# A change to a kernel

A Trainium2 kernel in raw Bass. Each change is traced through the code before it is run; then its result is given, and at the end why.

## The inputs

From the reference program:

~~~python
D_MODEL = 1024
BATCH = 1
SEQ = 256
DEPTH = 1
DEC_BATCH = 8
DEC_SEQ = 1
PAST_LEN = 1024
PAGE_SIZE = 128
HEAD_DIM = 64
A_HEADS = 8
A_KV_HEADS = 2
IDX_HEADS = 8
IDX_DIM = 64
IDX_TOPK = 256
B_HEADS = 8
B_KV_HEADS = 2
MOBA_BLOCK = 256
MOBA_TOPK = 3
D_FF = 2816
CONV_W = 3
ROPE_THETA = 10000.0
EPS = 1e-6
DSA_Q_BLOCK = 128
MOBA_Q_BLOCK = 16
NEG = -1e30
A_W = A_HEADS * HEAD_DIM
A_KV_W = A_KV_HEADS * HEAD_DIM
B_W = B_HEADS * HEAD_DIM
B_KV_W = B_KV_HEADS * HEAD_DIM
SPLITS = (A_W, A_KV_W, A_KV_W, IDX_HEADS * IDX_DIM, IDX_DIM, IDX_HEADS, B_W, B_KV_W, B_KV_W, D_MODEL, D_MODEL)
N_IN = sum(SPLITS)
kernel_name = 'hybrid_dsa_moba_convffn_step'
_drawn_inputs = setup_inputs
def setup_inputs(seed: int = 0) -> dict:
    key = jax.random.key(seed)
    ks = jax.random.split(key, 32)
    f32 = jnp.float32
    n_pages = PAST_LEN // PAGE_SIZE
    n_used = DEC_BATCH * n_pages
    n_pool = n_used + max(1, n_used // 4)
    def nrm(k, shape, scale=1.0):
        return scale * jax.random.normal(k, shape, f32)
    def gain(k, n):
        return 1.0 + 0.05 * jax.random.normal(k, (DEPTH, n), f32)
    page_table = jax.random.permutation(ks[0], n_pool)[:n_used].reshape(DEC_BATCH, n_pages).astype(jnp.int32)
    return {
        'x_prompt': nrm(ks[1], (BATCH, SEQ, D_MODEL)),
        'x_sample': nrm(ks[2], (DEC_BATCH, DEC_SEQ, D_MODEL)),
        'cache_a_k': nrm(ks[3], (DEPTH, n_pool, PAGE_SIZE, A_KV_HEADS, HEAD_DIM)),
        'cache_a_v': nrm(ks[4], (DEPTH, n_pool, PAGE_SIZE, A_KV_HEADS, HEAD_DIM)),
        'cache_idx_k': nrm(ks[5], (DEPTH, n_pool, PAGE_SIZE, IDX_DIM)),
        'cache_b_k': nrm(ks[6], (DEPTH, n_pool, PAGE_SIZE, B_KV_HEADS, HEAD_DIM)),
        'cache_b_v': nrm(ks[7], (DEPTH, n_pool, PAGE_SIZE, B_KV_HEADS, HEAD_DIM)),
        'state_conv': nrm(ks[8], (DEPTH, DEC_BATCH, CONV_W - 1, 2 * D_FF)),
        'page_table': page_table,
        'norm1': gain(ks[9], D_MODEL),
        'w_in': nrm(ks[10], (DEPTH, D_MODEL, N_IN), D_MODEL ** -0.5),
        'q_norm_a': gain(ks[11], HEAD_DIM),
        'k_norm_a': gain(ks[12], HEAD_DIM),
        'k_norm_idx': gain(ks[13], IDX_DIM),
        'q_norm_b': gain(ks[14], HEAD_DIM),
        'k_norm_b': gain(ks[15], HEAD_DIM),
        'w_proj_a': nrm(ks[16], (DEPTH, A_W, D_MODEL), A_W ** -0.5),
        'w_proj_b': nrm(ks[17], (DEPTH, B_W, D_MODEL), B_W ** -0.5),
        'w_out': nrm(ks[18], (DEPTH, D_MODEL, D_MODEL), D_MODEL ** -0.5),
        'norm2': gain(ks[19], D_MODEL),
        'w_up': nrm(ks[20], (DEPTH, D_MODEL, 2 * D_FF), D_MODEL ** -0.5),
        'conv_w': nrm(ks[21], (DEPTH, CONV_W, 2 * D_FF), CONV_W ** -0.5),
        'conv_b': nrm(ks[22], (DEPTH, 2 * D_FF), 0.01),
        'w_down': nrm(ks[23], (DEPTH, D_FF, D_MODEL), D_FF ** -0.5),
    }
def setup_inputs(seed=0):
    import zlib
    import numpy as np
    out = dict(_drawn_inputs(seed))
    spreads = {}
    factors = {'q_norm_a': 8.0, 'q_norm_b': 8.0, 'conv_b': 7.952}
    for name, (base, spread) in spreads.items():
        noise = np.random.default_rng([zlib.crc32(name.encode()), seed]).standard_normal(out[name].shape)
        drawn = base * np.exp(spread * noise) if base else spread * noise
        out[name] = __import__('jax').numpy.asarray(drawn.astype(out[name].dtype))
    for name, factor in factors.items():
        out[name] = (out[name] * factor).astype(out[name].dtype)
    return out
~~~

## The kernel

This version passes the check below. Parts that the changes do not touch are left out, as marked.

~~~python
from contextlib import ExitStack
import numpy as np
import concourse.bass as bass
from concourse import mybir
F32 = mybir.dt.float32
F32R = mybir.dt.float32r
I32 = mybir.dt.int32
ALU = mybir.AluOpType
ACT = mybir.ActivationFunctionType
AX_X = mybir.AxisListType.X
P = 128
D = 1024
KD = D // P
TP = 256
NB = 8
T = TP + NB
HD = 64
NH = 8
NJ = NH // 2
# ... lines 20 to 22 left out
CR = PAST // P
# ... lines 24 to 28 left out
NF = FF // P
# ... lines 30 to 41 left out
UNITS = [("ki", 0)] + [("qi", 0), ("qi", 1), ("kv", KA), ("qa", 0), ("qa", 1), ("kv", KB), ("qb", 0), ("qb", 1)]
# ... lines 43 to 56 left out
def unit_size(u):
    kind, v = UNITS[u]
    return KD * P if kind == "ki" else DOWN_K[v[1]][1] * 256 if kind == "down" else UW
TILES = [(0, 0, "ki")]
TILES += [(1 + i // 2, i % 2, "qi") for i in range(4)]
TILES += [(3, 0, "ka"), (3, 1, "va")]
TILES += [(4 + i // 2, i % 2, "qa") for i in range(4)]
TILES += [(6, 0, "kb"), (6, 1, "vb")]
TILES += [(7 + i // 2, i % 2, "qb") for i in range(4)]
TILES += [(9 + i // 2, i % 2, "gate") for i in range(16)]
NT_IN = len(TILES)
HALVES = 2 * NT_IN
HEADS = [t for t, x in enumerate(TILES) if x[2] not in ("va", "vb", "gate")]
# ... lines 70 to 109 stand in the diff
GR = 10
GATHERS = [(w, b) for w in ("idx", "keya", "keyb", "vala", "valb") for b in range(NB)]
# ... lines 112 to 122 stand in the diff
               ("block", NBLK), ("earlier", NBLK), ("rem", 1), ("selfmask", NB), ("page", P)):
    CONST[_n] = (_at, _at + _w)
    _at += _w
CW = _at
def constants():
    c = np.zeros((P, CW), np.float32)
# ... lines 129 to 132 left out
    put("headmean", (p[:, None] // HD == p[None] // HD) / HD)
    put("swap", p[:, None] == (p[None] // HD) * HD + (p[None] % HD + HD // 2) % HD)
    put("before", p[:, None] < p[None])
    half = HD // 2
# ... lines 137 to 154 left out
def build_layer(nc, io):
    ctx = ExitStack()
    with ctx:
        def sb(name, shape, dt=F32, where=ctx):
            return where.enter_context(nc.sbuf_tensor(name, shape, dt))
        def sem(name):
            return ctx.enter_context(nc.semaphore(name))
# ... lines 162 to 166 left out
        rot = sb("rot", [P, 2, T])
# ... lines 168 to 170 left out
        sq, qg = sqqg[:, 0:2, :], sqqg[:, 2:4, :]
        att_s = sqqg[:].rearrange("p a t -> p (a t)")[:, 0:6 * P].rearrange("p (a s) -> p a s", a=2)
        std = sb("std", [P, 2, T])
# ... lines 174 to 176 left out
        eps = sb("eps", [P, 2])
        rq = sb("rq", [P, 2 * NJ, 4 + NB])
# ... lines 179 to 191 left out
        index = sb("index", [P, NB], I32, where=early)
        kT = {n: sb(f"{n}T", [P, T], where=early) for n in ("ki", "ka", "kb", "va", "vb")}
        qT = {n: sb(f"{n}T", [P, NJ, T], where=early) for n in ("qi", "qa", "qb")}
        oT = {"a": qT["qi"], "b": sb("obT", [P, NJ, T], where=early)}
        stage = sb("stage", [P, 2, 512], where=early)
        tok = {n: sb(f"{n}tok", [P, 3, P], where=early) for n in ("ki", "ka", "kb", "va", "vb")}
        wiT = sb("wiT", [NH, T], where=early)
        wtok = sb("wtok", [P, 2, NH], where=early)
        wdiag = sb("wdiag", [NH, NB, NH], where=early)
        wbc = sb("wbc", [P, NB * NH], where=early)
        qbi = sb("qbi", [P, NB, 2, NH], where=early)
# ... lines 203 to 227 left out
        last = sb("last", [P, 2 + NB, 2 * NF])
# ... lines 229 to 232 left out
        pw = [ctx.enter_context(nc.psum_tensor(f"pw{i}", [P, 512], F32)) for i in range(8)]
        MISC = pw[7]
        S6 = pw[6][:, :].rearrange("p (c b h) -> p c b h", c=CR, b=NB)
        def K(name, r=slice(None)):
            a, b = CONST[name]
            return cst[r, a:b]
        s_ident, s_cst, s_bits, s_pages, s_gains, s_rows, s_x = (sem(n) for n in ("s_ident", "s_cst", "s_bits", "s_pages", "s_gains", "s_rows", "s_x"))
        raw_landed = [sem(f"raw_landed{i}") for i in range(RAW)]
        gathered = [sem(f"gathered{i}") for i in range(GR)]
        hi_done, lo_done_v, lo_done_p = sem("hi_done"), sem("lo_done_v"), sem("lo_done_p")
        pool_set, zero_set = sem("pool_set"), sem("zero_set")
        xt_ready, xt_copied_a, xt_copied_v = sem("xt_ready"), sem("xt_copied_a"), sem("xt_copied_v")
        rows_turned, rows_copied = sem("rows_turned"), sem("rows_copied")
        sq_ready, sq_used, std_ready = sem("sq_ready"), sem("sq_used"), sem("std_ready")
        sq_ready_v, xlo_ready_p, rms_ready = sem("sq_ready_v"), sem("xlo_ready_p"), sem("rms_ready")
        xn_ready, xhi_ready, xlo_ready = sem("xn_ready"), sem("xhi_ready"), sem("xlo_ready")
        acc_done, in_read, acc_read = sem("acc_done"), sem("in_read"), sem("acc_read")
        aux_done, qstd_ready, rope_done = sem("aux_done"), sem("qstd_ready"), sem("rope_done")
        stage_done, stage_read, pidx_used = sem("stage_done"), sem("stage_read"), sem("pidx_used")
        misc_done, misc_read, prepared = sem("misc_done"), sem("misc_read"), sem("prepared")
# ... lines 253 to 259 stand in the diff
        g_ready, g_hi, g_lo = sem("g_ready"), sem("g_hi"), sem("g_lo")
        last_ready, pre_ready, cs_ready, cs_silu = (sem(n) for n in ("last_ready", "pre_ready", "cs_ready", "cs_silu"))
        gs_ready, gs_hi, gs_lo = sem("gs_ready"), sem("gs_hi"), sem("gs_lo")
        lastrow_turned, lastrow_ready = sem("lastrow_turned"), sem("lastrow_ready")
        y_ready, y_turned, y_read = sem("y_ready"), sem("y_turned"), sem("y_read")
        kv_stored, stored = sem("kv_stored"), sem("stored")
# ... lines 266 to 269 left out
        def raw_part(u, a, b):
            slot = raw[:, u % RAW, :]
            if UNITS[u][0] not in ("qi", "qa", "qb"):
                return slot[:, a:b]
            return slot.rearrange("p (x j d) -> p j x d", j=2, d=HD)[:, :, a // P:b // P, :]
# ... lines 275 to 288 left out
        def head_factors(u):
            br, head = ATT[u]
            return rq[:, NJ * (br == "b") + head % NJ, head // NJ:4:2]
        def query_tile(n):
            t = HEADS[n]
            return t - 7 if TILES[t][2] == "qa" else NJ + t - 13
        block = ctx.enter_context(nc.Block())
        @block.sync
        def _(sp):
# ... lines 298 to 305 left out
            def load(u):
                kind, v = UNITS[u]
                slot = raw[:, u % RAW, :]
                wide = slot.rearrange("p (k n) -> p k n", n=256)
# ... lines 310 to 345 left out
            for r, name in enumerate(("q_norm_a", "k_norm_a", "k_norm_idx", "q_norm_b", "k_norm_b")):
                for g in range(2):
                    sp.dma_start(rows[2 * KD + r:2 * KD + r + 1, 0, g * HD:(g + 1) * HD], io[name]).then_inc(s_gains, 16)
# ... lines 349 to 356 left out
            st = io["state_conv"][0].rearrange("b s (j c) -> (b s j) c", c=P)
            sp.dma_start(rows[:, 3:8, :], st[0:5 * P].rearrange("(i p) c -> p i c", p=P)).then_inc(s_rows, 16)
            sp.dma_start(rows[0:HD, 8, :], st[5 * P:]).then_inc(s_rows, 16)
# ... lines 360 to 376 left out
        def _(pool):
# ... lines 378 to 393 left out
            def gather(i):
                what, b = GATHERS[i]
# ... lines 396 to 404 left out
                table = io[src][0].rearrange(pat, t=CR)
# ... lines 406 to 433 left out
            nc.gpsimd.tensor_tensor(pre[:], state[:, :, 0, :], tap(0), ALU.mult).then_inc(pool_order, 1)
            nc.gpsimd.tensor_tensor(cs[:, 0], state[:, :, 1, :], tap(1), ALU.mult).then_inc(pool_order, 1)
# ... lines 436 to 439 left out
            def sample_conv(n, part):
# ... lines 441 to 444 left out
                if part == 0:
# ... lines 446 to 450 left out
                    nc.gpsimd.tensor_tensor(halves(cs[:, 2]), halves(last[:, 2:2 + NB, :]), tap2, ALU.mult).then_inc(pool_order, 1)
                    pool.wait_ge(pool_order, 4 + n)
                    nc.gpsimd.tensor_tensor(halves(cs[:, 0]), halves(cs[:, 2]), halves(pre[:]), ALU.add).then_inc(cs_ready, 1)
                elif part == 1:
                    pool.wait_ge(cs_silu, n + 1)
                    nc.gpsimd.tensor_tensor(cs[:, 2, :, c], cs[:, 1, :, c], cs[:, 0, :, c2], ALU.mult).then_inc(gs_ready, 1)
                else:
                    pool.wait_ge(gs_hi, n + 1)
                    nc.gpsimd.tensor_tensor(glo[:, c, TP:T].rearrange("p j b -> p b j"), cs[:, 2, :, c],
                                            ghi[:, c, TP:T].rearrange("p j b -> p b j").bitcast(F32), ALU.subtract).then_inc(gs_lo, 1)
            for u in range(U_UP + 1, len(UNITS)):
                lo(u)
                if u <= U_DOWN:
                    j = u - 1 - U_UP
                    for i in range(2):
                        pool.wait_ge(z_ready, 2 * j + i + 1)
                        nc.gpsimd.tensor_copy(last[:, :, j + i * NF], zup[:, i, TP:TP + 2 + NB]).then_inc(last_ready, 1)
# ... lines 468 to 473 left out
        def _(act):
# ... lines 475 to 478 left out
            def hi(u):
# ... lines 480 to 483 left out
                nc.scalar.activation(split_part(whi, u, 0, n), raw_part(u, 0, n), ACT.Copy).then_inc(hi_done, 1)
            def token_std(n):
                act.wait_ge(sq_used, KD * (n + 1))
                nc.scalar.activation(std[:, 0, :], pw[2][:, 0:T], ACT.Sqrt, bias=eps[:, 0:1]).then_inc(std_ready, 1)
            act.wait_ge(pool_set, 3)
            ordered(nc.scalar.activation(std[:, 0, 0:1], eps[:, 0:1], ACT.Sqrt))
            for k in range(1, KD, 2):
                act.wait_ge(xt_ready, k + 1)
                nc.scalar.activation(xT[:, k, :], pw[k][:, 0:T], ACT.Copy).then_inc(xt_copied_a, 1)
# ... lines 493 to 499 left out
            for k in range(KD):
                act.wait_ge(xn_ready, k + 1)
                nc.scalar.activation(xhi[:, k, :], xn[:, k % 4, :], ACT.Copy).then_inc(xhi_ready, 1)
            GAIN = {"ki": 2 * KD + 2, "qa": 2 * KD, "ka": 2 * KD + 1, "qb": 2 * KD + 3, "kb": 2 * KD + 4}
            def evacuate(t):
                kind = TILES[t][2]
                bank = pw[t % 2]
                act.wait_ge(acc_done, t + 1)
                if kind == "gate":
                    nc.scalar.activation(gates[:, t - 17, :], bank[:, 0:T], ACT.Tanh, scale=0.5).then_inc(in_read, 1)
                elif kind in ("va", "vb"):
                    nc.scalar.activation(kT[kind][:], bank[:, 0:T], ACT.Copy).then_inc(in_read, 1)
                else:
                    n = HEADS.index(t)
                    if n == 0:
                        act.wait_ge(rows_copied, 1)
                        ordered(nc.scalar.activation(wiT[:], bank[HD:HD + NH, 0:T], ACT.Copy, scale=IDX_SCALE))
                    if n >= 2:
                        act.wait_ge(rope_done, n - 1)
                    r = slice(0, HD) if kind == "ki" else slice(0, P)
                    scale = gains[r, GAIN[kind]:GAIN[kind] + 1] if kind in GAIN else 1.0
                    ordered(nc.scalar.activation(qg[r, n % 2, :], bank[r, 0:T], ACT.Copy, scale=scale))
                    nc.scalar.activation(sq[r, n % 2, :], bank[r, 0:T], ACT.Square).then_inc(in_read, 1)
            def head_std(n):
                kind = TILES[HEADS[n]][2]
                if kind == "qi":
# ... lines 526 to 544 stand in the diff
                    nc.scalar.activation(tok[i][0:NB, 2, 0:w], bank[0:NB, 2 * P:2 * P + w], ACT.Copy).then_inc(stage_read, 1)
                    act.wait_ge(act_order, order[0])
                    act.wait_ge(stage_read, s + 1)
                    name = {"ki": "idx_k", "ka": "a_k", "va": "a_v", "kb": "b_k", "vb": "b_v"}[i]
                    pat = "b (i p) d -> p (b i) d" if i == "ki" else "b (i p) k d -> p (b i) (k d)"
# ... lines 550 to 562 stand in the diff
                    nc.scalar.activation(xhi[:, NJ * (br == "b") + j, :], oT[br][:, j, :], ACT.Copy).then_inc(o_hi, 1)
            def att_softmax(u):
                act.wait_ge(att_masked, u + 1)
                b = att_s[:, u % 2, :]
                m = att_m[:, u % 2, :]
                f = head_factors(u)
                nc.scalar.activation(b[:, 0:P], b[:, 0:P], ACT.Exp, bias=m[:, 2:3], scale=f[:, 0:1],
                                     accum_out=m[:, 4:5]).then_inc(att_exp, 1)
                nc.scalar.activation(b[:, P:3 * P], b[:, P:3 * P], ACT.Exp, bias=m[:, 3:4], scale=f[:, 1:2],
                                     accum_out=m[:, 5:6]).then_inc(att_exp, 1)
            for h in range(END):
# ... lines 574 to 576 left out
                if h % 2 == 1 and (t - 1) in HEADS:
# ... lines 578 to 586 left out
                for n, br in enumerate("ab"):
                    if h == EXP_AT[br]:
                        act.wait_ge(misc_read, MISC_NO["bc" + br] + 1)
# ... lines 590 to 594 left out
            for u in range(U_PROJ + 2, U_OUT):
                hi(u + 1)
                for i in range(4):
                    m = 4 * UNITS[u][1] + i
                    act.wait_ge(merged, m + 1)
                    nc.scalar.activation(ghi[:, m, :], gates[:, 8 + m, :], ACT.Copy, scale=0.5).then_inc(m_hi, 1)
            for u in range(U_OUT, U_UP):
                hi(u + 1)
                for i in range(2):
# ... lines 604 to 607 left out
                    nc.scalar.activation(sq[:, m % 2, :], xT[:, m, :], ACT.Square).then_inc(sq_ready, 1)
                    act.wait_ge(xn_ready, KD + m + 1)
                    nc.scalar.activation(xhi[:, m, :], qg[:, m % 2, :], ACT.Copy).then_inc(xhi_ready, 1)
            token_std(1)
            def up_tile(j, i):
# ... lines 613 to 615 left out
                nc.scalar.activation(cv[:, i, :], zup[:, i, 0:TP], ACT.Identity, scale=convp[:, 0, jt:jt + 1],
                                     bias=convp[:, 3, jt:jt + 1]).then_inc(c0_ready, 1)
# ... lines 618 to 621 left out
            def sample_hi(n):
                act.wait_ge(gs_ready, n + 1)
                c = slice(n * 11, (n + 1) * 11)
                nc.scalar.activation(ghi[:, c, TP:T].rearrange("p j b -> p b j"), cs[:, 2, :, c], ACT.Copy).then_inc(gs_hi, 1)
            def g_split(j):
                act.wait_ge(g_ready, j + 1)
                nc.scalar.activation(ghi[:, j, 0:TP], cv[:, 3, :], ACT.Copy).then_inc(g_hi, 1)
# ... lines 629 to 647 left out
            def y_copy(m):
                bank = pw[4 + m % 2]
# ... lines 650 to 652 left out
                nc.scalar.activation(ytok[0:NB, 2, c], bank[0:NB, 2 * P:3 * P], ACT.Copy).then_inc(y_read, 1)
            for u in range(U_DOWN, len(UNITS)):
                n = u - U_DOWN
                if n == 1:
                    act.wait_ge(lastrow_turned, 1)
                    ordered(nc.scalar.activation(lastrow[:, 0:4, :], pw[6][0:4 * NF, 0:512].rearrange("p (g c) -> p g c", c=P), ACT.Copy))
                    nc.scalar.activation(lastrow[:, 4, :], pw[7][0:4 * NF, 0:P], ACT.Copy).then_inc(lastrow_ready, 1)
# ... lines 660 to 667 left out
        def _(pe):
# ... lines 669 to 676 left out
            def weights(u, i):
                kind = UNITS[u][0]
# ... lines 679 to 689 left out
            def mean_square(n, k):
# ... lines 691 to 694 left out
                src = sq4[:, k % 4, :] if n == 0 else sq[:, k % 2, :]
                nc.tensor.matmul(pw[2][:, 0:T], mean[:], src, start=(k == 0), stop=(k == KD - 1)).then_inc(sq_used, 1)
            pe.wait_ge(s_ident, 16)
            pe.wait_ge(s_x, 48)
            for k in range(KD):
                c = slice(k * P, (k + 1) * P)
                for i in range(2):
                    nc.tensor.transpose(pw[k][:, i * P:(i + 1) * P], xtok[:, i, c], ident)
                nc.tensor.transpose(pw[k][:, TP:T], xsam[:, c], ident[0:NB, 0:NB]).then_inc(xt_ready, 1)
# ... lines 704 to 720 stand in the diff
                    return
                pe.wait_ge(stage_read, s + 1)
                st = stage[:, s % 2, :]
                if what == "idx":
                    pe.wait_ge(prepared, PREP_NO["qbi"])
                    for q in range(CR // 2):
                        ins = nc.tensor.matmul(S6[:, 2 * q:2 * q + 2, i, :], st[:, q * P:(q + 1) * P],
                                               qbi[:, i, :, :].rearrange("p g h -> p (g h)"), start=True, stop=True)
                    if i == NB - 1:
                        ins.then_inc(scores_done, 1)
                else:
                    b, half = i // 2, i % 2
                    if i == 0:
                        pe.wait_ge(prepared, PREP_NO["qbd" + what[3]])
                        pe.wait_ge(scores_read, 1 + (what == "keyb"))
                    for q in range(4):
                        ins = nc.tensor.matmul(S6[:, 4 * half + q, b, :], st[:, q * P:(q + 1) * P],
# ... lines 738 to 743 stand in the diff
                if s >= 2:
                    pe.wait_ge(stage_read, s - 1)
                if what == "tok":
                    t = {"ki": 0, "ka": 5, "va": 6, "kb": 11, "vb": 12}[i]
                    if i[0] == "v":
                        pe.wait_ge(in_read, t + 1)
                    else:
                        pe.wait_ge(rope_done, HEADS.index(t) + 1)
                    r = slice(0, HD) if i == "ki" else slice(0, P)
                    w = r.stop
                    for q in range(2):
                        nc.tensor.transpose(bank[:, q * P:q * P + w], kT[i][r, q * P:(q + 1) * P], ident[r, 0:w])
                    nc.tensor.transpose(bank[0:NB, 2 * P:2 * P + w], kT[i][r, TP:T], ident[r, 0:w]).then_inc(stage_done, 1)
                elif what in ("idx", "keya", "keyb"):
                    b, c0 = (i, 0) if what == "idx" else (i // 2, 4 * (i % 2))
                    g = G_NO[(what, b)]
                    pe.wait_ge(gathered[g % GR], 16 * (g // GR + 1))
                    for q in range(4):
                        ins = nc.tensor.transpose(bank[:, q * P:(q + 1) * P], ring[:, g % GR, (c0 + q) * P:(c0 + q + 1) * P], ident)
                    ins.then_inc(stage_done, 1)
                elif what == "pidx":
                    g, j = i // NJ, i % NJ
                    r = slice(g * HD, (g + 1) * HD)
# ... lines 767 to 772 stand in the diff
                        ins = nc.tensor.transpose(bank[:, q * P:(q + 1) * P], att_s[:, i % 2, q * P:(q + 1) * P], ident)
# ... lines 774 to 789 stand in the diff
                r = slice(g * HD, (g + 1) * HD)
# ... lines 791 to 797 stand in the diff
            def misc(m):
                n = MISC_NO[m]
                if n:
                    pe.wait_ge(misc_read, n)
                if m in PREP_NO:
                    pe.wait_ge(prepared, PREP_NO[m])
                if m == "page":
                    ins = nc.tensor.matmul(MISC[:, 0:NB], K("page", slice(0, NPG)), pages_f[:], start=True, stop=True)
# ... lines 806 to 809 left out
                elif m == "wdiag":
                    ins = nc.tensor.matmul(MISC[:, 0:NB * NH], ones[0:NH, :], wdiag[:].rearrange("p b h -> p (b h)"), start=True, stop=True)
                elif m == "sidx":
                    ins = nc.tensor.matmul(MISC[0:NB, 0:NB * NH], kT["ki"][0:HD, TP:T], qbi[0:HD, :, 0, :], start=True, stop=True)
                elif m in ("selfa", "selfb"):
                    if m == "selfb":
                        pe.wait_ge(prepared, PREP_NO["qbdb"])
# ... lines 817 to 823 left out
                    nc.tensor.matmul(MISC[:, NB:2 * NB], K("before"), cnt[:, NB:2 * NB], start=True, stop=True)
# ... lines 825 to 836 left out
                elif m[0:2] == "pv":
                    br, b0 = m[2], 4 * int(m[3])
                    pe.wait_ge(exp_done, "ab".index(br) + 1)
# ... lines 840 to 857 left out
            def branch_tile(n):
# ... lines 859 to 862 left out
                pe.wait_ge(o_lo, NJ * (1 + second))
                bank_free(t)
                split_product(pw[t % 2], weights(u, i), xhi, xlo, range(NJ), lambda k: NJ * second + k, True, True).then_inc(acc_done, 1)
# ... lines 866 to 875 left out
            for h in range(END):
                t = h // 2
                if t < NT_IN:
                    u, i, kind = TILES[t]
# ... lines 880 to 892 left out
                if h == 2:
                    pe.wait_ge(s_rows, 5 * 16)
                    turn_rows(1, P, 0, pw[4])
                    turn_rows(2, 4 * 2 * NF - P, P, pw[4]).then_inc(rows_turned, 1)
                    for q in range(4):
                        ins = turn_rows(3 + q, P, q * P, pw[5])
                    ins.then_inc(rows_turned, 1)
                    turn_rows(7, P, 0, pw[6])
# ... lines 901 to 908 stand in the diff
                    step(STEP_NO[st])
                if h in ATT_AT:
                    att_scores(ATT_AT.index(h))
                for m in MISC_AT.get(h, ()):
                    misc(m)
# ... lines 914 to 943 left out
            def turn_y(m):
                bank = pw[4 + m % 2]
# ... lines 946 to 950 left out
                nc.tensor.transpose(bank[0:NB, 2 * P:3 * P], xT[:, m, TP:T], ident).then_inc(y_turned, 1)
            pe.wait_ge(z_ready, 2 * NF - 2)
            for u in range(U_DOWN, len(UNITS)):
# ... lines 954 to 971 left out
                if u == U_DOWN:
                    pe.wait_ge(last_ready, 2 * NF)
                    lv = last[:].rearrange("p r j -> p (r j)")
                    for g in range(5):
                        bank = pw[6] if g < 4 else pw[7]
# ... lines 977 to 984 left out
        def _(dve):
            order = [0]
            def done(ins):
                ins.then_inc(vec_order, 1)
                order[0] += 1
                dve.wait_ge(vec_order, order[0])
# ... lines 991 to 995 left out
            for k in range(0, KD, 2):
# ... lines 997 to 1001 left out
                nc.vector.tensor_tensor(sq4[:, k % 4, :], xT[:, k, :], xT[:, k, :], ALU.mult).then_inc(sq_ready_v, 1)
# ... lines 1003 to 1006 left out
            nc.vector.tensor_scalar(index[:], MISC[:, 0:NB], float(P // NPG), K("rem"), ALU.mult, ALU.add).then_inc(misc_read, 1)
# ... lines 1008 to 1017 left out
            for k in range(KD):
                if k >= 4:
                    dve.wait_ge(xlo_ready_p if k % 2 else xlo_ready, k // 2 - 1)
                nc.vector.scalar_tensor_tensor(out=xn[:, k % 4, :], in0=xT[:, k, :], scalar=gains[:, k:k + 1],
                                               in1=rstd[:], op0=ALU.mult, op1=ALU.mult).then_inc(xn_ready, 1)
                if k % 2 == 1:
                    xlo_part(k - 1)
            lo(1)
            def rope(n):
                t = HEADS[n]
                kind = TILES[t][2]
# ... lines 1029 to 1035 stand in the diff
                if kind == "qi":
                    nc.vector.tensor_tensor(dst, rot[r, 0, :], rot[r, 1, :], ALU.add).then_inc(rope_done, 1)
                    dve.wait_ge(rope_done, n + 1)
                    return
                if kind[0] == "q":
                    nc.vector.tensor_tensor(dst, rot[r, 0, :], rot[r, 1, :], ALU.add).then_inc(vec_order, 1)
                    dve.wait_ge(qstd_ready, sum(TILES[x][2] != "qi" for x in HEADS[:n + 1]))
                    f = rq[:, query_tile(n), :]
                    nc.vector.reciprocal(f, f).then_inc(vec_order, 1)
                    order[0] += 2
                    dve.wait_ge(vec_order, order[0])
                    nc.vector.tensor_tensor(dst[:, TP:T], dst[:, TP:T], f[:, 4:], ALU.mult).then_inc(rope_done, 1)
                    dve.wait_ge(rope_done, n + 1)
                    return
                dve.wait_ge(qstd_ready, sum(TILES[x][2] != "qi" for x in HEADS[:n + 1]))
                nc.vector.tensor_tensor(rot[r, 0, :], rot[r, 0, :], rot[r, 1, :], ALU.add).then_inc(vec_order, 1)
                nc.vector.reciprocal(std[r, n % 2, :], std[r, n % 2, :]).then_inc(vec_order, 1)
                order[0] += 2
                dve.wait_ge(vec_order, order[0])
                nc.vector.tensor_tensor(dst, rot[r, 0, :], std[r, n % 2, :], ALU.mult).then_inc(rope_done, 1)
                dve.wait_ge(rope_done, n + 1)
# ... lines 1057 to 1059 left out
            def prep(m):
# ... lines 1061 to 1100 left out
                elif m in ("dena", "denb"):
                    dve.wait_ge(exp_done, "ab".index(m[3]) + 1)
# ... lines 1103 to 1161 left out
                    done(nc.vector.tensor_tensor(gs[:, 1], gs[:, 1], per_block("earlier"), ALU.mult))
# ... lines 1163 to 1191 left out
            def sample_scores():
                dve.wait_ge(scores_done, 1)
                tmp = big["b"][:, 0:CR].rearrange("p c b h -> p c (b h)")
                nc.vector.scalar_tensor_tensor(out=tmp, in0=pw[6][:, :].rearrange("p (c x) -> p c x", c=CR), scalar=0.0,
                                               in1=wbc[:].rearrange("p (o x) -> p o x", o=1).broadcast_to([P, CR, NB * NH]),
                                               op0=ALU.max, op1=ALU.mult).then_inc(scores_read, 1)
                dve.wait_ge(scores_read, 1)
                done(nc.vector.tensor_reduce(sx[:, :, 0:CR].rearrange("p b c -> p c b"), big["b"][:, 0:CR], AX_X, ALU.add))
            def prompt_scores(i):
                s = STEP_NO[("pidx", i)]
                dve.wait_ge(stage_read, s + 1)
                before = K("causal") if i == 0 else pscore[:]
                if i:
                    dve.wait_ge(pidx_used, i)
                done(nc.vector.scalar_tensor_tensor(out=pscore[:, 0:P], in0=stage[:, s % 2, 0:P], scalar=wtok[:, 0, i:i + 1],
                                                    in1=before[:, 0:P], op0=ALU.mult, op1=ALU.add))
                nc.vector.scalar_tensor_tensor(out=pscore[:, P:3 * P], in0=stage[:, s % 2, P:3 * P], scalar=wtok[:, 1, i:i + 1],
                                               in1=before[:, P:3 * P], op0=ALU.mult, op1=ALU.add).then_inc(pidx_used, 1)
            tiles_q = (slice(0, P), slice(P, 3 * P))
            def prompt_top8():
                dve.wait_ge(pidx_used, NH)
                for q, c in enumerate(tiles_q):
                    done(nc.vector.max(out=top8[:, q, :], in_=pscore[:, c]))
                for q, c in enumerate(tiles_q):
                    done(nc.vector.match_replace(out=pscore[:, c], in_to_replace=top8[:, q, :], in_values=pscore[:, c], imm_value=LOWEST))
# ... lines 1217 to 1227 stand in the diff
                    dve.wait_ge(stage_done, STEP_NO[("att", u - 2)] + 1)
                bias = pbias[:] if ATT[u][0] == "a" else K("causal")
                m = att_m[:, u % 2, :]
                for q, c in enumerate(tiles_q):
                    done(nc.vector.tensor_tensor_reduce(att_s[:, u % 2, c], pw[2 + u % 2][:, c], bias[:, c], 1.0, LOWEST,
                                                        ALU.add, ALU.max, m[:, q:q + 1]))
                nc.vector.scalar_tensor_tensor(out=m[:, 2:4], in0=m[:, 0:2], scalar=-1.0, in1=head_factors(u),
                                               op0=ALU.mult, op1=ALU.mult).then_inc(att_masked, 1)
            def att_normalise(u):
# ... lines 1237 to 1239 left out
                done(nc.vector.tensor_scalar(att_s[:, u % 2, 0:P], att_s[:, u % 2, 0:P], m[:, 6:7], None, ALU.mult))
                nc.vector.tensor_scalar(att_s[:, u % 2, P:3 * P], att_s[:, u % 2, P:3 * P], m[:, 7:8], None, ALU.mult).then_inc(att_norm, 1)
            def split_o(br):
                for j in range(NJ):
                    i = NJ * (br == "b") + j
                    dve.wait_ge(o_hi, i + 1)
                    nc.vector.tensor_tensor(xlo[:, i, :], oT[br][:, j, :], xhi[:, i, :].bitcast(F32), ALU.subtract).then_inc(o_lo, 1)
            def gated(n):
# ... lines 1248 to 1250 left out
                nc.vector.scalar_tensor_tensor(out=g, in0=g, scalar=1.0, in1=pw[t % 2][:, 0:T], op0=ALU.add, op1=ALU.mult).then_inc(acc_read, 1)
# ... lines 1252 to 1254 left out
            def merged_lo(m):
                dve.wait_ge(m_hi, m + 1)
                nc.vector.scalar_tensor_tensor(out=glo[:, m, :], in0=gates[:, 8 + m, :], scalar=0.5, in1=ghi[:, m, :].bitcast(F32),
                                               op0=ALU.mult, op1=ALU.subtract).then_inc(m_lo, 1)
            for h in range(END):
# ... lines 1260 to 1262 left out
                if h > HALVES:
                    gated(h - HALVES - 1)
                for m in MISC_AT.get(h - 1, ()):
                    if m != "page":
                        post(m)
                if h == 22:
# ... lines 1269 to 1276 stand in the diff
                    att_mask(ATT_AT.index(h - 1))
                if starts_unit(h) is not None:
                    lo(starts_unit(h) + 1)
                if h == 3:
                    dve.wait_ge(rows_turned, 2)
                    nc.vector.tensor_copy(convp[:].rearrange("p w j -> p (w j)"), pw[4][:, 0:4 * 2 * NF]).then_inc(rows_copied, 1)
                    sv = state[:].rearrange("p b s j -> p (b s j)")
                    dve.wait_ge(rows_turned, 3)
# ... lines 1285 to 1302 stand in the diff
                if n % 4 == 0:
                    lo(U_PROJ + n // 4 + 1)
                gated(n)
                if n >= 9:
                    merged_lo(n - 9)
            merged_lo(7)
            def residual(m):
# ... lines 1310 to 1315 left out
                nc.vector.tensor_scalar(qg[:, m % 2, :], xT[:, m, :], gains[:, KD + m:KD + m + 1], None, ALU.mult).then_inc(xn_ready, 1)
            def residual_lo(m):
                dve.wait_ge(xhi_ready, KD + m + 1)
                nc.vector.tensor_tensor(xlo[:, m, :], qg[:, m % 2, :], xhi[:, m, :].bitcast(F32), ALU.subtract).then_inc(xlo_ready, 1)
# ... lines 1320 to 1328 left out
            nc.vector.reciprocal(rstd[:], std[:, 0, :]).then_inc(rms_ready, 1)
            dve.wait_ge(rms_ready, 1)
            def scaled(j, i):
# ... lines 1332 to 1336 left out
                nc.vector.tensor_tensor(zup[:, i, 2:2 + T], up_bank(T_UP + t)[:, 0:T], rstd[:], ALU.mult).then_inc(z_ready, 1)
            def conv(j, i):
# ... lines 1339 to 1344 left out
                nc.vector.scalar_tensor_tensor(out=cv[:, i, :], in0=zup[:, i, 2:2 + TP], scalar=convp[:, 2, jt:jt + 1],
                                               in1=cv[:, i, :], op0=ALU.mult, op1=ALU.add).then_inc(conv_done, 1)
            def g_lo_part(j):
                dve.wait_ge(g_hi, j + 1)
                nc.vector.tensor_tensor(glo[:, j, 0:TP], cv[:, 3, :], ghi[:, j, 0:TP].bitcast(F32), ALU.subtract).then_inc(g_lo, 1)
            for j in range(NF):
# ... lines 1351 to 1361 left out
                nc.vector.tensor_tensor(cv[:, 3, :], cv[:, 2, :], cv[:, 1, :], ALU.mult).then_inc(g_ready, 1)
# ... lines 1363 to 1380 left out
def kernel(**inputs):
# ... lines 1382 to 1386 left out
    for name, a in [(n, inputs[n]) for n in _INS] + [("consts", consts), ("bits", bits)]:
        a = np.ascontiguousarray(a)
        arrays["in_" + name] = a
        io[name] = nc.dram_tensor("in_" + name, a.shape, mybir.dt.from_np(a.dtype), kind="ExternalInput").ap()
    for name, shape in _OUTS:
        io[name] = nc.dram_tensor("out_" + name, shape, F32, kind="ExternalOutput").ap()
# ... lines 1393 to 1395 left out
~~~

## The check

Each version is built for the chip and then run in the instruction-level simulator with its race detector on. The run must end, and the outputs must be finite and agree with the reference within bounds. A version can fail by a data race, a semaphore race, a deadlock, NaN or inf, wrong values, a read of memory that it has not written, or a refusal by the build. The simulator fills memory that was never written with NaN and refuses most reads of bytes that still belong to an earlier tile.

## Change 1, to the kernel above

~~~diff
--- before.py
+++ after.py
@@ -70,40 +70,41 @@
 NHEADT = len(HEADS)
 T_UP = NT_IN + 16 + 8
 ATT = [(br, j + NJ * g) for br in "ab" for j in range(NJ) for g in range(2)]
-ATT_AT = [37 + (u * 9) // 4 for u in range(len(ATT))]
+ATT_AT = [37 + (u * 17) // 8 for u in range(len(ATT))]
 END = HALVES + 8
 STEPS_AT = {}
-def place(table, h, item):
-    table.setdefault(h, []).append(item)
+def place(table, h, item, first=False):
+    table.setdefault(h, []).insert(0 if first else len(table.get(h, [])), item)
 place(STEPS_AT, 8, ("tok", "ki"))
 for _b in range(NB):
     place(STEPS_AT, 13 + _b, ("idx", _b))
 place(STEPS_AT, 21, ("tok", "va"))
 place(STEPS_AT, 22, ("tok", "ka"))
 for _i in range(NH):
-    place(STEPS_AT, 23 + _i, ("pidx", _i))
+    place(STEPS_AT, 13 + _i, ("pidx", _i))
 for _i in range(2 * NB):
     place(STEPS_AT, 25 + _i, ("keya", _i))
 place(STEPS_AT, 31, ("tok", "vb"))
 place(STEPS_AT, 32, ("tok", "kb"))
 for _i in range(2 * NB):
-    place(STEPS_AT, 42 + _i, ("keyb", _i))
+    place(STEPS_AT, 44 + _i * 13 // 16, ("keyb", _i))
 for _u in range(len(ATT)):
-    place(STEPS_AT, ATT_AT[_u] + 2, ("att", _u))
+    place(STEPS_AT, ATT_AT[_u] + 3, ("att", _u))
+    place(STEPS_AT, ATT_AT[_u] + 4, ("val", _u), first=True)
 STEPS = [s for h in sorted(STEPS_AT) for s in STEPS_AT[h]]
 STEP_NO = {s: i for i, s in enumerate(STEPS)}
 LEVELS = 16
 MISC_AT = {-1: ["page"], 6: ["wtok"], 7: ["wdiag"], 14: ["sidx"]}
 for _i in range(LEVELS + 1):
     place(MISC_AT, 23 + _i, ("count", _i))
-for _h, _m in ((40, "ties"), (41, "selfa"), (42, "maxa"), (43, "bca"), (46, "dena"), (54, "pva0"), (55, "tva0"),
-               (56, "pva1"), (57, "tva1"), (58, "selfb"), (59, "gate"), (60, "maxb"), (61, "bcb"), (64, "denb"),
-               (65, "pvb0"), (66, "tvb0"), (67, "pvb1"), (68, "tvb1")):
+for _h, _m in ((41, "ties"), (42, "selfa"), (44, "maxa"), (46, "bca"), (50, "dena"), (51, "pva0"), (52, "tva0"),
+               (55, "pva1"), (56, "tva1"), (57, "selfb"), (59, "gate"), (61, "maxb"), (63, "bcb"), (67, "pvb0"),
+               (68, "denb"), (69, "tvb0"), (70, "pvb1"), (71, "tvb1")):
     place(MISC_AT, _h, _m)
 MISC_NO = {m: i for i, m in enumerate(x for h in sorted(MISC_AT) for x in MISC_AT[h])}
-EXP_AT = {"a": 45, "b": 63}
-PREP_AT = {-1: ["page"], 7: ["wdiag"], 13: ["qbi"], 25: ["qbda"], 40: ["ties"], 41: ["qbdb"], 42: ["maxa"],
-           43: ["bca"], 46: ["dena"], 59: ["gate"], 60: ["maxb"], 61: ["bcb"], 64: ["denb"]}
+EXP_AT = {"a": 48, "b": 65}
+PREP_AT = {-1: ["page"], 7: ["wdiag"], 13: ["qbi"], 25: ["qbda"], 40: ["ties"], 41: ["qbdb"], 43: ["maxa"],
+           45: ["bca"], 49: ["dena"], 58: ["gate"], 60: ["maxb"], 62: ["bcb"], 67: ["denb"]}
 for _i in range(LEVELS + 1):
     PREP_AT.setdefault(23 + _i, []).insert(0, ("count", _i))
 PREP_NO = {m: i + 1 for i, m in enumerate(x for h in sorted(PREP_AT) for x in PREP_AT[h])}
@@ -112,11 +113,10 @@
 G_NO = {g: i for i, g in enumerate(GATHERS)}
 def used_at(i):
     what, b = GATHERS[i]
-    if what == "idx":
-        return 13 + b
-    if what in ("keya", "keyb"):
-        return {"keya": 25, "keyb": 42}[what] + 2 * b + 1
-    return {"vala": 54, "valb": 65}[what] + 2 * (b // 4)
+    if what[:3] == "val":
+        return next(h for h in MISC_AT if f"pv{what[3]}{b // 4}" in MISC_AT[h])
+    last = (what, b if what == "idx" else 2 * b + 1)
+    return next(h for h in STEPS_AT if last in STEPS_AT[h])
 CONST = {}
 _at = 0
 for _n, _w in (("ident", P), ("headmean", P), ("swap", P), ("before", P), ("cos", T), ("sin", T), ("causal", 3 * P),
@@ -253,7 +253,6 @@
         scores_done, scores_read, values_used = sem("scores_done"), sem("scores_read"), sem("values_used")
         exp_done = sem("exp_done")
         att_scored, att_masked, att_exp, att_norm = (sem(n) for n in ("att_scored", "att_masked", "att_exp", "att_norm"))
-        att_out, att_taken = sem("att_out"), sem("att_taken")
         vec_order, act_order, pool_order = sem("vec_order"), sem("act_order"), sem("pool_order")
         o_hi, o_lo, merged, m_hi, m_lo = (sem(n) for n in ("o_hi", "o_lo", "merged", "m_hi", "m_lo"))
         z_ready, c0_ready, conv_done, silu_ready = (sem(n) for n in ("z_ready", "c0_ready", "conv_done", "silu_ready"))
@@ -526,19 +525,17 @@
                     return
                 act.wait_ge(aux_done, n + 1)
                 if kind[0] == "q":
-                    nc.scalar.activation(rq[:, query_tile(n), :], pw[2][:, 0:4 + NB], ACT.Sqrt, bias=eps[:, 1:2],
+                    nc.scalar.activation(rq[:, query_tile(n), :], pw[2 + n % 2][:, T:T + 4 + NB], ACT.Sqrt, bias=eps[:, 1:2],
                                          scale=SCALE ** -2).then_inc(qstd_ready, 1)
                 else:
                     r = slice(0, HD) if n == 0 else slice(0, P)
-                    nc.scalar.activation(std[r, n % 2, :], pw[2][r, 0:T], ACT.Sqrt, bias=eps[r, 0:1]).then_inc(qstd_ready, 1)
+                    nc.scalar.activation(std[r, n % 2, :], pw[3 - n % 2][r, 0:T], ACT.Sqrt, bias=eps[r, 0:1]).then_inc(qstd_ready, 1)
             def stage_copy(s):
                 what, i = STEPS[s]
                 bank = pw[4 + s % 2]
                 act.wait_ge(stage_done, s + 1)
                 if s >= 2 and STEPS[s - 2][0] == "pidx":
                     act.wait_ge(pidx_used, STEPS[s - 2][1] + 1)
-                if s >= 2 and STEPS[s - 2][0] == "att":
-                    act.wait_ge(att_out, STEPS[s - 2][1] + 1)
                 if what == "tok":
                     w = HD if i == "ki" else P
                     ordered(nc.scalar.activation(tok[i][:, 0:2, 0:w], bank[:, 0:2 * P].rearrange("p (i c) -> p i c", c=P)[:, :, 0:w], ACT.Copy))
@@ -550,13 +547,17 @@
                     act.dma_start(io["p_" + name][0].rearrange(pat, p=P), tok[i][:, 0:2, 0:w]).then_inc(kv_stored, 16)
                     pat = "b s d -> (b s) d" if i == "ki" else "b s k d -> (b s) (k d)"
                     act.dma_start(io["s_" + name][0].rearrange(pat), tok[i][0:NB, 2, 0:w]).then_inc(kv_stored, 16)
+                elif what == "val":
+                    br, head = ATT[i]
+                    r = slice(head // NJ * HD, (head // NJ + 1) * HD)
+                    nc.scalar.activation(oT[br][r, head % NJ, 0:TP], bank[r, 0:TP], ACT.Copy).then_inc(stage_read, 1)
                 elif what == "pidx":
                     nc.scalar.activation(stage[:, s % 2, 0:3 * P], bank[:, 0:3 * P], ACT.Relu).then_inc(stage_read, 1)
                 else:
                     n = 3 * P if what == "att" else 512
                     nc.scalar.activation(stage[:, s % 2, 0:n], bank[:, 0:n], ACT.Copy).then_inc(stage_read, 1)
             def split_o(br):
-                act.wait_ge(att_taken, len(ATT) // 2 * (1 + (br == "b")))
+                act.wait_ge(stage_read, STEP_NO[("val", len(ATT) // 2 * (1 + (br == "b")) - 1)] + 1)
                 act.wait_ge(misc_read, MISC_NO["tv" + br + "1"] + 1)
                 wait_unit_used(act, U_PROJ - 1)
                 for j in range(NJ):
@@ -704,17 +705,20 @@
             def aux(n):
                 r = slice(0, HD) if n == 0 else slice(0, P)
                 pe.wait_ge(in_read, HEADS[n] + 1)
-                if n >= 1:
+                kind = TILES[HEADS[n]][2]
+                wide = [TILES[HEADS[x]][2][0] == "k" for x in (n, max(n - 1, 0))]
+                if n >= 1 and any(wide):
                     pe.wait_ge(rope_done, n)
-                    pe.wait_ge(qstd_ready, sum(TILES[t][2] != "qi" for t in HEADS[:n]))
-                kind = TILES[HEADS[n]][2]
+                elif n >= 2:
+                    pe.wait_ge(rope_done, n - 1)
+                bank = pw[2 + n % 2]
                 if kind in ("qa", "qb"):
                     for q in range(2):
-                        nc.tensor.matmul(pw[2][:, 2 * q:2 * q + 2], sq[:, n % 2, q * P:(q + 1) * P], K("headmean")[:, 0:P:HD], start=True, stop=True)
-                    nc.tensor.matmul(pw[2][:, 4:4 + NB], K("headmean"), sq[:, n % 2, TP:T], start=True, stop=True)
+                        nc.tensor.matmul(bank[:, T + 2 * q:T + 2 * q + 2], sq[:, n % 2, q * P:(q + 1) * P], K("headmean")[:, 0:P:HD], start=True, stop=True)
+                    nc.tensor.matmul(bank[:, T + 4:T + 4 + NB], K("headmean"), sq[:, n % 2, TP:T], start=True, stop=True)
                 elif kind != "qi":
-                    nc.tensor.matmul(pw[2][r, 0:T], K("headmean", r)[:, r], sq[r, n % 2, :], start=True, stop=True)
-                nc.tensor.matmul(pw[3][r, 0:T], K("swap", r)[:, r], qg[r, n % 2, :], start=True, stop=True).then_inc(aux_done, 1)
+                    nc.tensor.matmul(pw[3 - n % 2][r, 0:T], K("headmean", r)[:, r], sq[r, n % 2, :], start=True, stop=True)
+                nc.tensor.matmul(bank[r, 0:T], K("swap", r)[:, r], qg[r, n % 2, :], start=True, stop=True).then_inc(aux_done, 1)
             def consume(s):
                 what, i = STEPS[s]
                 if what not in ("idx", "keya", "keyb"):
@@ -738,6 +742,16 @@
                                                qbd[what[3]][:, b, :], start=True, stop=True)
                     if i == 2 * NB - 1:
                         ins.then_inc(scores_done, 1)
+            def att_values(u, s):
+                br, head = ATT[u]
+                g = head // NJ
+                r = slice(g * HD, (g + 1) * HD)
+                assert STEPS[s - 1] == ("att", u)
+                pe.wait_ge(stage_read, s)
+                st, v, out = stage[:, (s - 1) % 2, :], tok["v" + br], pw[4 + s % 2]
+                nc.tensor.matmul(out[r, 0:P], v[:, 0, r], st[:, 0:P], start=True, stop=True)
+                nc.tensor.matmul(out[r, P:2 * P], v[:, 0, r], st[:, P:2 * P], start=True, stop=False)
+                nc.tensor.matmul(out[r, P:2 * P], v[:, 1, r], st[:, 2 * P:3 * P], start=False, stop=True).then_inc(stage_done, 1)
             def step(s):
                 what, i = STEPS[s]
                 bank = pw[4 + s % 2]
@@ -767,6 +781,8 @@
                     nc.tensor.matmul(bank[:, 0:P], qT["qi"][r, j, 0:P], kT["ki"][r, 0:P], start=True, stop=True)
                     nc.tensor.matmul(bank[:, P:3 * P], qT["qi"][r, j, P:2 * P], kT["ki"][r, 0:2 * P],
                                      start=True, stop=True).then_inc(stage_done, 1)
+                elif what == "val":
+                    att_values(i, s)
                 else:
                     pe.wait_ge(att_norm, i + 1)
                     for q in range(3):
@@ -774,16 +790,6 @@
                     ins.then_inc(stage_done, 1)
                 if s >= 1:
                     consume(s - 1)
-            def att_values(u):
-                br, head = ATT[u]
-                g = head // NJ
-                r = slice(g * HD, (g + 1) * HD)
-                s = STEP_NO[("att", u)]
-                pe.wait_ge(stage_read, s + 1)
-                st, v, out = stage[:, s % 2, :], tok["v" + br], pw[2 + u % 2]
-                nc.tensor.matmul(out[r, 0:P], v[:, 0, r], st[:, 0:P], start=True, stop=True)
-                nc.tensor.matmul(out[r, P:2 * P], v[:, 0, r], st[:, P:2 * P], start=True, stop=False)
-                nc.tensor.matmul(out[r, P:2 * P], v[:, 1, r], st[:, 2 * P:3 * P], start=False, stop=True).then_inc(att_out, 1)
             def att_scores(u):
                 br, head = ATT[u]
                 g, j = head // NJ, head % NJ
@@ -791,7 +797,7 @@
                 if u < 2:
                     pe.wait_ge(rope_done, NHEADT)
                 else:
-                    pe.wait_ge(att_taken, u - 1)
+                    pe.wait_ge(att_masked, u - 1)
                 bank, q, k = pw[2 + u % 2], qT["q" + br], kT["k" + br]
                 nc.tensor.matmul(bank[:, 0:P], q[r, j, 0:P], k[r, 0:P], start=True, stop=True)
                 nc.tensor.matmul(bank[:, P:3 * P], q[r, j, P:2 * P], k[r, 0:2 * P], start=True, stop=True).then_inc(att_scored, 1)
@@ -901,8 +907,6 @@
                     turn_rows(8, HD, P, pw[6]).then_inc(rows_turned, 1)
                 if h % 2 == 1 and (t - 1) in HEADS:
                     aux(HEADS.index(t - 1))
-                if h - 3 in ATT_AT:
-                    att_values(ATT_AT.index(h - 3))
                 for st in STEPS_AT.get(h, ()):
                     if STEP_NO[st] == 0:
                         pe.wait_ge(rows_copied, 4)
@@ -1029,7 +1033,7 @@
                 r = slice(0, HD) if n == 0 else slice(0, P)
                 dst = kT[kind][r, :] if kind[0] == "k" else qT[kind][r, t - {"qi": 1, "qa": 7, "qb": 13}[kind], :]
                 dve.wait_ge(aux_done, n + 1)
-                nc.vector.tensor_tensor(rot[r, 0, :], pw[3][r, 0:T], K("sin", r), ALU.mult).then_inc(vec_order, 1)
+                nc.vector.tensor_tensor(rot[r, 0, :], pw[2 + n % 2][r, 0:T], K("sin", r), ALU.mult).then_inc(vec_order, 1)
                 nc.vector.tensor_tensor(rot[r, 1, :], qg[r, n % 2, :], K("cos", r), ALU.mult).then_inc(vec_order, 1)
                 order[0] += 2
                 dve.wait_ge(vec_order, order[0])
@@ -1217,11 +1221,6 @@
             def prompt_bias():
                 done(nc.vector.tensor_scalar(pscore[:], pscore[:], LOWEST / 2, NEG, ALU.is_gt, ALU.mult))
                 done(nc.vector.tensor_tensor(pbias[:], pscore[:], K("causal"), ALU.add))
-            def att_take(u):
-                br, head = ATT[u]
-                r = slice(head // NJ * HD, (head // NJ + 1) * HD)
-                dve.wait_ge(att_out, u + 1)
-                nc.vector.tensor_copy(oT[br][r, head % NJ, 0:TP], pw[2 + u % 2][r, 0:TP]).then_inc(att_taken, 1)
             def att_mask(u):
                 dve.wait_ge(att_scored, u + 1)
                 if u >= 2:
@@ -1269,8 +1268,8 @@
                     sample_scores()
                 for m in PREP_AT.get(h, ()):
                     prep(m)
-                if h - 4 in ATT_AT:
-                    att_take(ATT_AT.index(h - 4))
+                if h % 2 == 0 and (t - 2) in HEADS:
+                    rope(HEADS.index(t - 2))
                 if h - 2 in ATT_AT:
                     att_normalise(ATT_AT.index(h - 2))
                 if h - 1 in ATT_AT:
@@ -1285,18 +1284,12 @@
                     nc.vector.tensor_copy(sv[:, 0:512], pw[5][:, :]).then_inc(rows_copied, 1)
                     dve.wait_ge(rows_turned, 4)
                     nc.vector.tensor_copy(sv[:, 512:], pw[6][:, 0:NB * 4 * NF - 512]).then_inc(rows_copied, 1)
-                if h % 2 == 0 and (t - 2) in HEADS:
-                    rope(HEADS.index(t - 2))
-                if 23 <= h < 23 + NH:
-                    prompt_scores(h - 23)
-                if 31 <= h < 35:
+                if 14 <= h < 14 + NH:
+                    prompt_scores(h - 14)
+                if 22 <= h < 30:
                     prompt_top8()
-                    prompt_top8()
-                if h == 35:
+                if h == 30:
                     prompt_bias()
-            for u in range(len(ATT)):
-                if ATT_AT[u] + 4 >= END:
-                    att_take(u)
             split_o("b")
             gated(7)
             for n in range(8, 16):
~~~

### Trace

1. The hunks, in order.
 - `ATT_AT` spacing becomes 17/8. `place` gains `first`. `pidx` moves to 13+i, `keyb` moves to 44 + i * 13 // 16, `att` moves to +3, and a new `("val", u)` step sits at +4.
 - `MISC_AT`, `EXP_AT`, `PREP_AT` and `used_at` are retimed.
 - `att_out` and `att_taken` are removed.
 - `head_std` and `aux` alternate banks pw[2] and pw[3], with q statistics at columns T to T+11.
 - `stage_copy` gains a `val` branch that writes `oT`. ACT's `split_o` waits on `stage_read`.
 - `att_values` now runs as a step in pw[4+s%2]. `att_scores` waits on `att_masked`.
 - On DVE, `rope` moves earlier, `att_take` goes, and `prompt_scores`, `prompt_top8` and `prompt_bias` move earlier.

2. Schedule. `ATT_AT` is 37,39,41,43,45,47,49,51,54,56,...,66,68. `att` steps fall at 40,42,...,54,57,...,71 and `val` at 41,43,...,55,58,...,72. NT_IN is 33, HALVES 66 and END 74, so every step lies inside the loop and the deleted tail loop loses nothing. `keyb` is at 44,44,45,46,47,48,48,49,...,55,56.

3. Does `assert STEPS[s - 1] == ("att", u)` hold? At 44 the list is keyb0, keyb1, att2. At 45 `first=True` gives val2, keyb2. At 54 it is keyb13, att7, and at 55 val7, keyb14. At 40 it is keya15, att0, and at 41 val0. No hour holds both an `att` and a `val`, so it holds. `insert` on the list from `setdefault` is also sound.

4. Are qi heads roped before `pidx` at 13? The `pidx` branch shows no wait. At h=13 PE first runs `aux(5)` for tile 5 ("ka"), where `any(wide)` is true and `pe.wait_ge(rope_done, 5)` covers ki and all four qi tiles. DVE ropes tile 4 at h=12. That wait closes it.

5. Stage slots: tok ki is s=0, idx b is s=1+2b, pidx i is s=2+2i. All `pidx` use slot 0 and bank pw[4]; all `idx` use slot 1 and pw[5]. The copy at s=4 overwrites what DVE reads for pidx0, and `act.wait_ge(pidx_used, ...)` asks for 1. At s=3, stage_done 4 comes after `consume(1)` in step 2 on PE, whose matmuls complete in program order. At s=18, after pidx7 at s=16, ACT waits for pidx_used 8, before keya1 (s=20) reuses slot 0.

6. Can this loop deadlock? The copy of pidx1 at h=14 needs DVE's `prompt_scores(0)` at h=14, which needs stage_read 3, the copy of s=2. Before it DVE has `rope(5)`, fed by PE and ACT work of h=13, and a possible `lo`, which follows ACT's `hi`. Lines 578 to 586, where `hi` is presumably issued, are left out. Before its matmuls, PE step 4 needs only stage_read 3. No cycle shows in print.

7. The later prompt work: `prompt_scores(7)` is at h=21, top8 runs eight times at 22 to 29 (formerly four hours of two), and bias is at 30. The first `att_mask` is at 38. The count is unchanged. Aliasing of `pscore` is left out.

8. `aux` WAR, with banks alternating. For a q tile n, a non-wide case waits `rope_done, n - 1`, so rope(n-2), the previous user of that bank, has finished. For qa/qb, `rope` waits `qstd_ready` before its last increment, so ACT's square root of n-2 is covered too. Around k tiles both banks are touched, and both the k tile and its successor take `rope_done, n`. Columns reach 276 of 512. Each later `start=True` clears bits, not data, and these matmuls are single groups.

9. Is there a conflict inside one q tile? After `aux_done`, ACT reads `pw[2 + n % 2][:, T:T + 4 + NB]` and DVE reads `pw[2 + n % 2][r, 0:T]` with nothing between them. Formerly these were pw[2] and pw[3]. The Trainium skill's PSUM page says two engines in one bank and quadrant collide, reads against reads included. So on silicon this is a hazard. No bytes overlap and neither access writes, so an overlap detector for data finds nothing; whether the check flags read with read is not shown. This remains open.

10. `val` traced: step s waits stage_read s (the `att` copy), reads `stage[(s-1)%2]`, and writes pw[4+s%2] after stage_read s-1 freed that bank. ACT waits stage_done s+1 and copies 64 partitions to the same partitions of `oT`. The next overwrite of the `att` slot, at s+1, waits stage_done s+2, after the value matmuls. `consume` returns for `val`. `oT["a"]` aliases `qT["qi"]`, whose `pidx` reads PE finished long before.

11. `att_scores(u)` waits att_masked u-1, so mask u-2 has read its bank. The values no longer live there, so the dropped `att_taken` wait is not needed. For u<2, `rope_done` 15 covers the `aux` banks. `att_mask` still waits for the transpose of u-2 before overwriting `att_s`.

12. `keyb` consume starts in step keyb1 at 44 and needs scores_read 2. The printed place for that increment is missing; maxa preparation moved to 43 and `keyb` to 44, which keeps the old distance of a hour. keya15 is consumed in step att0 at 40, ahead of it.

13. Misc chain: maxa 44, prep bca 45, bca 46, EXP 48, prep dena 49, dena 50, pva0 51; for b: 61, 62, 63, 65, then pvb0 67, denb 68, tvb0 69. Does the result of pvb0 need denb first? The post functions are left out; tvb0 still follows denb. Undecided, no fault visible.

14. Ring of 10: pva1 at 55 needs gathers up to 31, which reuse slots through keyb5, read by h=52. valb1 reuses keyb7, read at 56, well before 67. No cycle.

15. ACT's `split_o` waits on its own stage_read of val7 (h=55) or val15 (h=72). Branch b could formerly be met only after att15's copy at 72, and the DVE counterpart follows the loop.

16. Weighing: every write-to-read and reuse is closed by a printed wait. The riskiest access is the shared ACT and DVE read of one bank for q tiles; between writer and readers it is ordered by `aux_done`, and reuse by `rope_done`. If the check counts read-read bank conflicts, a data race is met first; otherwise a pass is the forecast.

Verdict before the run: it passes the check (chance of passing: 66 in 100).

### Result

The version failed with a data race.

~~~text
PsumBankConflict: PSUM bank conflict (core 0): Activation READ(pw2) and the earlier DVE READ(pw2) both use PSUM bank 2, partitions 0-31, and nothing orders them: the earlier instruction is DVE instruction #75 and engine Activation is only synchronized with DVE instructions through #72.
Prior Instruction I-6019 : DVE TensorTensor wait:S[aux_done]>=7 out=[dt.float32@rot_set:[[528, 128], [1, 264]]] in=[dt.float32@pw2_set:[[512, 128], [1, 264]], dt.float32@cst_set+776:[[1569, 128], [1, 264]]] op=AluOpType.mult  update:S[vec_order]++1
Current Instruction I-823 : ACT Activation wait:S[aux_done]>=7 out=[dt.float32@rq_set:[[96, 128], [1, 12]]] in=[dt.float32@pw2_set+264:[[512, 128], [1, 12]], dt.float32@eps_set+1:[[2, 128], [1, 1]], 64, 0] func=ActivationFunctionType.Sqrt  update:S[qstd_ready]++1
~~~

## Trying a fix

Step 9 found this: `aux_done` 7 is n = 6, the first "qa" tile, whose ACT square root at column 264 and DVE sine product share `pw2`. A repair can order the two reads or put them in separate banks; `rope` can take its `qstd_ready` wait first, keeping both alternating banks. The k tiles already use two banks.

~~~diff
--- before.py
+++ after.py
@@ -1034,4 +1034,6 @@
                 dst = kT[kind][r, :] if kind[0] == "k" else qT[kind][r, t - {"qi": 1, "qa": 7, "qb": 13}[kind], :]
                 dve.wait_ge(aux_done, n + 1)
+                if kind in ("qa", "qb"):
+                    dve.wait_ge(qstd_ready, sum(TILES[x][2] != "qi" for x in HEADS[:n + 1]))
                 nc.vector.tensor_tensor(rot[r, 0, :], pw[2 + n % 2][r, 0:T], K("sin", r), ALU.mult).then_inc(vec_order, 1)
                 nc.vector.tensor_tensor(rot[r, 1, :], qg[r, n % 2, :], K("cos", r), ALU.mult).then_inc(vec_order, 1)
~~~

The square root of tile n now completes before DVE opens the same bank, for every "qa" and "qb" tile. The count is the one `rope` already waits for a few instructions later, and between the two places only `vec_order` rises, so no new cycle is expected. What remains is a fault hidden behind this one: the left-out aliasing of `pscore`, or `pvb0` placed before `denb`. That risk is moderate. Chance of passing: 77 in 100.

The patched version passed the check.

The run confirms that ordering the two reads is enough for the check; the patched version was not run on a chip. The patch cures the fault. It gives up the overlap of the sine product, and of the cosine product queued behind it, with the square root. The later `qstd_ready` wait in the same branch stays and is now redundant. Placing the new wait after a reordered cosine product, which reads only `qg` and the constants, would hold back only the sine product of the two; that placement was not run.

## Why change 1 failed

The rule that decides the case is bank by quadrant, whatever the columns. It stands in the message and on the Trainium skill's PSUM page, which includes ScalarE reads against VectorE reads. Before the change the statistics stood in pw[2] and the swap product in pw[3], so separate banks protected the pair. On a chip the page reports `PSUM_COLLISION`, status 1004 and mostly wrong data for overlapping reads, so a run could be harmed.

The trace in hindsight. Step 9 asked the right question and cited the rule that includes reads against reads. It then said that "an overlap detector for data finds nothing" and left the point open; step 16 turned that into a forecast of a pass.

The assumption was that the checker compares bytes. The description of the check names a data race and does not say whether a PSUM bank conflict counts as one, but the page's rule covers reads against reads, and the code of the failing version shows no wait between the two. Step 16 called this the riskiest access, and the rule should have decided the verdict.

Step 16's "every write-to-read and reuse is closed by a printed wait" counted writes and reuse only, and steps 12 and 13 had themselves left the `scores_read` increment and the `post` functions unseen. The recounts of hours, slots and gathers in steps 2, 3, 5 and 14 hold, and the patched version passed with that schedule unchanged.

To carry over. When a change packs results that two engines read into one PSUM bank, look for a completion wait, direct or through another engine, between those readers per bank and quadrant, even for reads of disjoint columns; a shared producer semaphore alone does not order them. The same rule covers writes, and accesses to different banks or different quadrants need no such wait.
